# A change to a kernel

A Trainium2 kernel in raw Bass. Each change is traced through the code before it is run; then its result is given, and at the end why.

## The inputs

From the reference program:

~~~python
D_MODEL = 1024
BATCH = 1
SEQ = 2048
DEPTH = 1
CHUNK = 64
EPS = 1e-6
NEG = -1e30
A_HEADS = 8
A_KV_HEADS = 2
A_HEAD_DIM = 64
A_WINDOW = 128
A_WIN_CHUNKS = A_WINDOW // CHUNK
B_HEADS = 8
B_HEAD_DIM = 64
B_KV_RANK = 128
IDX_HEADS = 8
IDX_DIM = 64
TOPK_MAX = 256
Q_BLOCK = 128
REL_BUCKETS = 32
REL_MAX_DIST = 128
N_BIAS_HEADS = A_HEADS + B_HEADS
D_FF = ((-(-8 * D_MODEL // 3)) + 255) // 256 * 256
A_Q_W = A_HEADS * A_HEAD_DIM
A_KV_W = A_KV_HEADS * A_HEAD_DIM
B_Q_W = B_HEADS * B_HEAD_DIM
IDX_Q_W = IDX_HEADS * IDX_DIM
SPLITS = [A_Q_W, A_KV_W, A_KV_W, B_Q_W, B_KV_RANK, IDX_Q_W, IDX_DIM, IDX_HEADS, D_MODEL, D_MODEL]
D_IN = sum(SPLITS)
kernel_name = "hybrid_swa_sink_dsa_gated_trunk"
_drawn_inputs = setup_inputs
def setup_inputs(seed: int = 0) -> dict:
    key = jax.random.key(seed)
    ks = jax.random.split(key, 20)
    f32 = jnp.float32
    def nrm(k, shape, scale):
        return jax.random.normal(k, shape, f32) * scale
    def gain(k, shape):
        return 1.0 + 0.02 * jax.random.normal(k, shape, f32)
    return {
        "x": jax.random.normal(ks[0], (BATCH, SEQ, D_MODEL), f32),
        "norm1_g": gain(ks[1], (DEPTH, D_MODEL)),
        "w_in": nrm(ks[2], (DEPTH, D_MODEL, D_IN), D_MODEL ** -0.5),
        "rel_bias": nrm(ks[3], (REL_BUCKETS, N_BIAS_HEADS), 0.5),
        "sinks": nrm(ks[4], (DEPTH, A_HEADS), 0.5),
        "kv_norm_g": gain(ks[5], (DEPTH, B_KV_RANK)),
        "w_uk": nrm(ks[6], (DEPTH, B_KV_RANK, B_HEAD_DIM), B_KV_RANK ** -0.5),
        "w_uv": nrm(ks[7], (DEPTH, B_KV_RANK, B_HEAD_DIM), B_KV_RANK ** -0.5),
        "w_branch_a": nrm(ks[8], (DEPTH, A_Q_W, D_MODEL), A_Q_W ** -0.5),
        "w_branch_b": nrm(ks[9], (DEPTH, B_Q_W, D_MODEL), B_Q_W ** -0.5),
        "w_out": nrm(ks[10], (DEPTH, D_MODEL, D_MODEL), D_MODEL ** -0.5),
        "norm2_g": gain(ks[11], (DEPTH, D_MODEL)),
        "w_ffn_gate": nrm(ks[12], (DEPTH, D_MODEL, D_FF), D_MODEL ** -0.5),
        "w_ffn_up": nrm(ks[13], (DEPTH, D_MODEL, D_FF), D_MODEL ** -0.5),
        "w_ffn_down": nrm(ks[14], (DEPTH, D_FF, D_MODEL), D_FF ** -0.5),
        "norm_f_g": gain(ks[15], (D_MODEL,)),
    }
def setup_inputs(seed=0):
    import zlib
    import numpy as np
    out = dict(_drawn_inputs(seed))
    spreads = {}
    factors = {'norm1_g': 5.125, 'sinks': 8.0, 'kv_norm_g': 8.0, 'norm2_g': 3.851, 'norm_f_g': 2.862}
    for name, (base, spread) in spreads.items():
        noise = np.random.default_rng([zlib.crc32(name.encode()), seed]).standard_normal(out[name].shape)
        drawn = base * np.exp(spread * noise) if base else spread * noise
        out[name] = __import__('jax').numpy.asarray(drawn.astype(out[name].dtype))
    for name, factor in factors.items():
        out[name] = (out[name] * factor).astype(out[name].dtype)
    return out
~~~

## The kernel

This version passes the check below. Parts that the changes do not touch are left out, as marked.

~~~python
import numpy as np
import concourse.bass as bass
from concourse import mybir
from contextlib import ExitStack
P = 128
ROWS = 512
JT = ROWS // P
HEADS, HD = 8, 64
KVH = 2
NEG = -1e30
EPS = 1e-6
LOWEST = -3e38
# ... lines 13 to 20 left out
    def made(self, sem, key, by=1):
        self.now[sem.name] = self.now.get(sem.name, 0) + by
        self.seen[(sem.name, key)] = self.now[sem.name]
        return by
    def n(self, sem, key):
        return self.known.get((sem.name, key), 1)
def trunk_program(nc, io, known):
# ... lines 28 to 30 left out
    SEQ, D = x.shape[1], x.shape[2]
    DFF = io["w_ffn_gate"].shape[2]
    NB = SEQ // ROWS
    KT = D // P
# ... lines 35 to 40 left out
    n, made = C.n, C.made
    w_in = io["w_in"][0]
    COL = dict(aq=0, ak=512, av=640, bq=768, lat=1280, iq=1408, ikw=1920, gate=1992)
    with ExitStack() as ctx:
# ... lines 45 to 65 left out
        G1, G2 = (new(s, [P, KT], f32) for s in ("G1", "G2"))
# ... lines 67 to 92 left out
        HThi, HTlo = at("HThi", [P, KT, ROWS], f32r, r3), at("HTlo", [P, KT, ROWS], f32r, r3 + 16384)
# ... lines 94 to 122 left out
        OTB = at("OTB", [P, ET, ROWS], f32, r3)
        SCD = at("SCD", [P, JT, SEQ], f32, rX)
        EQD = at("EQD", [P, JT, 2 * SEQ], bf16, rX)
        CSD = at("CSD", [P, SEQ], f32, rX + 32768)
        MASK = at("MASK", [P, JT, SEQ], bf16, rK)
        OThi = [at(f"OThi{i}", [P, ET, ROWS], f32r, r1 + 16384 * i) for i in range(2)]
        OTlo = [at(f"OTlo{i}", [P, ET, ROWS], f32r, r1 + 8192 + 16384 * i) for i in range(2)]
        XH = at("XH", [P, JT, D], f32, r1)
        X1 = at("X1", [P, JT, D], f32, r1 + 16384)
        SL = at("SL", [P, 2, ROWS], f32, r1)
        SQJ = at("SQJ", [P, ROWS], bf16, rO)
        GFB = at("GFB", [P, D], f32, r3 + 12288)
        H2hi, H2lo = at("H2hi", [P, KT, ROWS], f32r, rQ), at("H2lo", [P, KT, ROWS], f32r, rM)
        GL = at("GL", [P, 2, 2, ROWS], f32, rM)
        M1 = at("M1", [P, 2, ROWS], f32, rM + 8192)
        MGhi, MGlo = at("MGhi", [P, KT, ROWS], f32r, r3), at("MGlo", [P, KT, ROWS], f32r, r3 + 16384)
        FFhi, FFlo = at("FFhi", [P, SLOTS, ROWS], f32r, r3), at("FFlo", [P, SLOTS, ROWS], f32r, r3 + 16384)
        BANK = [ctx.enter_context(nc.psum_tensor(f"BANK{i}", [P, ROWS], f32)) for i in range(4)]
        LP = [ctx.enter_context(nc.psum_tensor(f"LP{i}", [P, LGW], f32)) for i in range(2)]
        def sem(name):
            return ctx.enter_context(nc.semaphore(name))
        ident_in, const_in, ones_set = sem("ident_in"), sem("const_in"), sem("ones_set")
        ftab_ready, ftab_out, tab_in, taba_ready = (sem(s) for s in ("ftab_ready", "ftab_out", "tab_in", "taba_ready"))
        wu_hi, wu_ready = sem("wu_hi"), sem("wu_ready")
        w_in_sem = [sem(f"w_loaded{i}") for i in range(2)]
        w_hi, w_split = sem("w_hi"), sem("w_split")
        bank_full, logits_full, trans_full = sem("bank_full"), sem("logits_full"), sem("trans_full")
        x_in = [sem(f"x_in{j}") for j in range(JT)]
        xr_in = [sem(f"xr_in{j}") for j in range(JT)]
        ss_ready, x_scaled, sq_ready = sem("ss_ready"), sem("x_scaled"), sem("sq_ready")
        var_ready, std_ready, rinv_ready = sem("var_ready"), sem("std_ready"), sem("rinv_ready")
        h_ready, h_hi, h_split = sem("h_ready"), sem("h_hi"), sem("h_split")
        q_hi, q_ready = sem("q_hi"), sem("q_ready")
        k_hi, k_ready, kw_ready, iw_ready = sem("k_hi"), sem("k_ready"), sem("kw_ready"), sem("iw_ready")
        lat_ready, lat_norm, lat_hi, lat_split = sem("lat_ready"), sem("lat_norm"), sem("lat_hi"), sem("lat_split")
        v_hi, v_ready, vat_ready, carried = sem("v_hi"), sem("v_ready"), sem("vat_ready"), sem("carried")
        kat_ready = sem("kat_ready")
        q_out = [sem(f"q_out{i}") for i in range(2)]
        ak_out, va_out, kb_out, vb_out, sc_out = (sem(s) for s in ("ak_out", "va_out", "kb_out", "vb_out", "sc_out"))
        a_in, b_in, sc_in = sem("a_in"), sem("b_in"), sem("sc_in")
        relu_ready, score_added, score_ready = sem("relu_ready"), sem("score_added"), sem("score_ready")
        topk_step, dropped, mask_ready = sem("topk_step"), sem("dropped"), sem("mask_ready")
        threshold_set, tiles_counted = sem("threshold_set"), sem("tiles_counted")
        found_ready, tile_signed, big_set, root_loaded = sem("found_ready"), sem("tile_signed"), sem("big_set"), sem("root_loaded")
# ... lines 167 to 172 stand in the diff
        pt_hi, pt_ready = sem("pt_hi"), sem("pt_ready")
        o_step, o_ready, ot_ready = sem("o_step"), sem("o_ready"), sem("ot_ready")
        oh_ready, os_ready = sem("oh_ready"), sem("os_ready")
        gated, merged, m_hi, m_split = sem("gated"), sem("merged"), sem("m_hi"), sem("m_split")
        silu_ready, ff_ready, ff_hi, ff_split = (sem(s) for s in ("silu_ready", "ff_ready", "ff_hi", "ff_split"))
        rows_added, rows_squared = sem("rows_added"), sem("rows_squared")
        rows_normed = [sem(f"rows_normed{i}") for i in range(2)]
        gf_in, y_ready = sem("gf_in"), sem("y_ready")
        out_done = [sem(f"out_done{j}") for j in range(JT)]
        LOW4 = [t[:, h * ROWS:(h + 1) * ROWS] for t in LP for h in range(2)]
        TP = [t.rearrange("p (e q) -> p e q", e=4) for t in BANK[1:4]]
        def bank(key):
            return BANK[C.known.get(("bank use", key), 0) % 4]
        def low_bank(key):
            return LOW4[C.known.get(("low use", key), 0) % 4]
        def rows_bank(stage, b, half, j):
            return (bank if half else low_bank)((*stage, b, half, j))
        def rows_job(stage, b, half, q, j):
            return (*stage, b, half, q) if j == JT - 1 else (*stage, b, half, q, j)
        def scores_bank(u, c):
            return low_bank(("lg", u)) if u[0:2] == (0, "b") else logits((u, c))
        def branch_bank(b, m, s):
            return (bank if m > 1 or s else low_bank)(("br", b, m, s))
        def logits(key):
            return LP[(n(logits_full, key) - 1) % 2]
        def trans(key):
            return TP[(n(trans_full, key) - 1) % 3]
        def weights(w, rows, c0, width=P):
            return w[rows[0] * P:(rows[-1] + 1) * P, c0:c0 + width].rearrange("(k p) c -> p k c", p=P)
        def proj_jobs(b, kind, tiles, width=P):
            return [((kind, b, m), weights(w_in, range(KT), COL[kind] + m * P, width)) for m in range(tiles)]
        def ffn_jobs(b, part):
            jobs = []
            for i in part:
                jobs.append((("fg", b, i), weights(io["w_ffn_gate"][0], range(KT), i * P)))
                jobs.append((("fu", b, i), weights(io["w_ffn_up"][0], range(KT), i * P)))
            return jobs + row_jobs(("fd", part[0]), b, io["w_ffn_down"][0], part)
        def row_jobs(stage, b, w, part):
            return [(rows_job(stage, b, half, q, JT - 1), weights(w, part[2 * q:2 * q + 2], half * ROWS, ROWS))
                    for half in range(D // ROWS) for q in range(len(part) // 2)]
        def projections(b):
            jobs = proj_jobs(b, "iq", ET) + proj_jobs(b, "ikw", 1, HD + HEADS) + proj_jobs(b, "lat", 1)
            jobs += proj_jobs(b, "av", 1) + proj_jobs(b, "ak", 1) + proj_jobs(b, "aq", ET) + proj_jobs(b, "bq", ET)
            return jobs + proj_jobs(b, "gate", 2 * KT)
        BRANCHES = [(m + i, s) for m in range(0, KT, 2) for s in range(2) for i in range(2)]
        def output_jobs(b):
            jobs = []
            for m in range(0, KT, 2):
                for s, w in enumerate(("w_branch_a", "w_branch_b")):
                    jobs.append((("br", b, m + 1, s), weights(io[w][0], range(ET), m * P, 2 * P)))
            jobs += row_jobs(("wo",), b, io["w_out"][0], range(KT))
# ... lines 224 to 228 left out
        SECOND += [("gate", m) for m in range(2 * KT)]
# ... lines 230 to 235 left out
        def units(b, kind):
            return [(b, kind, j, h) for j in range(JT) for h in range(0, HEADS, 4 if kind == "a" else 1)]
# ... lines 238 to 242 left out
        def chunks_of(u):
            b, kind, j, _ = u
            return [(0, LGW)] if kind == "a" else chunks(key_tiles(b, kind, j)[0] * P)
# ... lines 246 to 248 left out
        def pair_heads(b, kind, p):
            items = units(b, kind)
# ... lines 251 to 269 left out
        def mask_times(b):
            times = [first_at(b, "a", p) - 6 for p in range(PAIRS)]
            for p in range(PAIRS):
                steps = 2 * len(chunks_of(pair_heads(b, "b", p)[0][1]))
# ... lines 274 to 277 left out
        def score_times(b):
            times = [first_at(b, "a", p) - 9 for p in range(PAIRS)]
            masks, ring, k = mask_times(b)[PAIRS:], 2 if b else 4, 0
            for p in range(PAIRS):
                for _, u, _ in pair_heads(b, "b", p):
                    for c, w in chunks_of(u):
# ... lines 284 to 289 left out
        def exp_times(b):
            times = [first_at(b, "a", p) - 4 for p in range(PAIRS)]
            for p in range(PAIRS):
                i, count = first_at(b, "b", p), len(groups(b, "b", p))
                times += [i - (4 if count > 3 else 3), i - 2]
                if len(chunks_of(pair_heads(b, "b", p)[0][1])) > 1:
# ... lines 296 to 333 left out
        def _(sp):
# ... lines 335 to 344 left out
            def spill_queries(key):
# ... lines 346 to 349 left out
                sp.dma_start(io["qsp"]["ab".index(kind[0]), b, m], QS[r][:, :, :].bitcast(f32).rearrange("p s r -> p (s r)")
                             ).then_inc(q_out[r], 16)
            def spill(key):
                kind, b, m = key
                rows = slice(b * ROWS, (b + 1) * ROWS)
                if kind == "iq" and m == 0 and b + 1 < NB:
                    sp.wait_ge(bank_full, n(bank_full, ("xt", b, KT - 1)))
# ... lines 357 to 377 left out
                if kind == "gate" and m == 2 * KT - 1 and 0 < b < NB - 1:
# ... lines 379 to 401 left out
            def load_queries(b, kind, i):
                s, q = a_in if kind == "a" else b_in, QH[kind][:, 4 * i:4 * i + 4, :].bitcast(f32)
                made(s, (b, 3 + i), 16)
                sp.dma_start(q.rearrange("p (m s) r -> p m (s r)", s=2),
                             io["qsp"]["ab".index(kind), b, 2 * i:2 * i + 2].rearrange("m p c -> p m c")).then_inc(s, 16)
# ... lines 407 to 418 left out
            def first_attention(t):
                if t == 22:
                    load_tables()
                if t == 23:
                    sp.wait_ge(mask_ready, n(mask_ready, (0, JT - 1)))
                    sp.wait_ge(bank_full, n(bank_full, ("iwt", NB - 1)))
                    sp.wait_ge(va_out, n(va_out, NB - 1))
                    for i in range(3):
                        load_window(0, i)
                if t == 24:
                    sp.wait_ge(kb_out, n(kb_out, (NB - 1, 1)))
                    sp.wait_ge(vb_out, n(vb_out, NB - 1))
                    load_keys(0, 2)
                if t == 28:
                    sp.wait_ge(logits_full, n(logits_full, ("idx",) + score_units(NB - 1)[-1][0:4]))
                    load_queries(0, "a", 0)
                    load_queries(0, "a", 1)
                if t == 29:
                    load_keys(0, 0)
                    load_keys(0, 1)
                    spill_scores(NB - 1, 0)
                if t == 30:
                    spill_scores(NB - 1, 1)
                if t == 31:
                    spill_scores(NB - 1, 2)
                if t == 32:
                    spill_scores(NB - 1, 3)
                    load_queries(0, "b", 0)
                    load_queries(0, "b", 1)
            load_x(0)
            LAG, PROJ = 6, NB * len(projections(0))
            for i, (key, src) in enumerate(JOBS):
                k, width = src.shape[1], src.shape[2]
                if LAG <= i < PROJ:
                    spill(JOBS[i - LAG][0])
                if 10 <= i < 26:
                    write_table(i - 10)
                first_attention(i - PROJ + len(projections(NB - 1)))
                if i >= 2:
                    sp.wait_ge(w_split, i - 1)
                if width > P:
                    raw = WRAW[i % 2][:, :, :].rearrange("p (k s) c -> p k (s c)", k=k)
                else:
                    raw = WRAW[i % 2][:, 0:k, 0:width]
# ... lines 463 to 468 stand in the diff
                        load_scores(b + 1, key[2] // 2)
                    late = [(f, b, m) for m in (FT - 2, FT - 1) for f in ("fg", "fu")] + [("fd", LAST, b, 0, q) for q in range(2)]
                    if key in late:
                        k = late.index(key)
                        if k == 0:
                            sp.wait_ge(mask_ready, n(mask_ready, (b + 1, JT - 1)))
                        (load_window if k < 3 else load_keys)(b + 1, k % 3)
                    if key in (("fd", LAST, b, 0, 2), ("fd", LAST, b, 1, 0)):
                        sp.wait_ge(bank_full, n(bank_full, ("fu", b, FT - 1)))
                        load_queries(b + 1, "a", key[3])
                    if key in (("fd", LAST, b, 1, 1), ("fd", LAST, b, 1, 2)):
                        load_queries(b + 1, "b", key[4] - 1)
                if key == ("fg", b, LAST + 2):
                    sp.wait_ge(bank_full, n(bank_full, rows_job(("fd", PARTS[-2][0]), b, 1, len(PARTS[-2]) // 2 - 1, JT - 1)))
                    made(gf_in, b, 16)
                    sp.dma_start(GFB[:, :], io["norm_f_g"].partition_broadcast(P)).then_inc(gf_in, 16)
                if key == ("fd", LAST, b, 1, len(PARTS[-1]) // 2 - 1):
                    for j in range(JT):
                        sp.wait_ge(y_ready, n(y_ready, (b, j)))
                        sp.dma_start(out[0, b * ROWS + j * P:b * ROWS + (j + 1) * P, :], X1[:, j, :]).then_inc(out_done[j], 16)
            for j in range(JT):
                sp.wait_ge(out_done[j], 16 * NB)
        @block.gpsimd
        def _(pool):
            def attend(b, first_job):
                def add_sink(i):
                    u = units(b, "a")[i]
                    h0 = u[3]
                    pool.wait_ge(masked, n(masked, (u, 0)))
                    nc.gpsimd.tensor_tensor(SN[:, i % 4, :], SINK[:, h0:h0 + 4], MX[:, i % 4, :], ALU.subtract
                                            ).then_inc(sink_ready, made(sink_ready, u))
                def whole_sums(kind, q):
                    j, hs = q // 2, slice(4 * (q % 2), 4 * (q % 2) + 4)
                    if kind == "b" and len(chunks_of(units(b, "b")[4 * q])) == 1:
                        return
                    last = (b, "a", 2 * q + 1) if kind == "a" else (units(b, "b")[4 * q + 3], 1)
                    pool.wait_ge(probs, n(probs, last))
                    nc.gpsimd.tensor_tensor(RS[:, j, hs], RS[:, j, hs], ES[:, j, hs], ALU.add
                                            ).then_inc(sums_whole, made(sums_whole, (b, kind, q)))
                if b == 0:
                    pool.wait_ge(ident_in, 16)
                    nc.gpsimd.tensor_tensor(FOLD[:, :], IDENT[:, 0:HD], IDENT[:, HD:P], ALU.add).then_inc(fold_set, 1)
                for i in range(FIRST, len(all_groups(b)) + AFTER):
                    for kind, q in QUADS:
                        if i == quad_end(b, kind, q):
                            whole_sums(kind, q)
                    for u in range(PAIRS // 2):
                        if i == first_at(b, "a", 2 * u + 1) - 6:
                            add_sink(u)
                    if i == first_at(b, "b", 0):
                        split(first_job)
                        split(first_job + 1)
            def split(i):
                src = JOBS[i][1]
                k, width = (src.shape[1], src.shape[2]) if src.shape[2] <= P else (SLOTS, P)
                raw = WRAW[i % 2][:, 0:k, 0:width]
                hi, lo = WHI[i % 2][:, 0:k, 0:width], WLO[i % 2][:, 0:k, 0:width]
                pool.wait_ge(w_in_sem[i % 2], 16 * (i // 2 + 1))
# ... lines 527 to 531 left out
            for i, (key, _) in enumerate(JOBS):
                if key[0] == "br" and key[2:] == (1, 0):
                    attend(key[1], i)
                if key[0] != "br" or key[2] > 1:
                    split(i)
        @block.tensor
        def _(pe):
# ... lines 539 to 572 left out
            def branch(b, m, s, beside=None):
# ... lines 574 to 576 left out
                for c in range(2):
                    dst = take("bank" if m or s else "low", *((m_split, (b, m + c)) if s else (gated, (b, m + c, s))),
                               ("br", b, m + c, s))
# ... lines 580 to 588 left out
                    last.then_inc(bank_full, made(bank_full, ("br", b, m + c, s)))
# ... lines 590 to 697 left out
            def attend(b):
                def queries_keys():
                    pe.wait_ge(a_in, n(a_in, (b, 4)))
                    for u in units(b, "a"):
# ... lines 702 to 704 left out
                        dst = take("logits", masked, (u, 0))
# ... lines 706 to 717 left out
                    for u in units(b, "b"):
# ... lines 719 to 721 left out
                        for c, w in chunks_of(u):
                            dst = take("logits", masked, (u, c)) if b else take("low", masked, (u, c), ("lg", u))
# ... lines 724 to 756 left out
                    for e, t in enumerate(groups(b, kind, p)[g]):
                        v = VA[:, first + t - b * JT + 1, p // 2 % 2, :] if kind == "a" else VB[:, t, :]
                        nc.tensor.matmul(dst, v, PThi[r][:, 2 * e:2 * e + 2, :].rearrange("p h q -> p (h q)"),
                                         start=(t == 0), stop=False, skip_group_check=True)
                        last = nc.tensor.matmul(dst, v, PTlo[r][:, 2 * e:2 * e + 2, :].rearrange("p h q -> p (h q)"),
                                                start=False, stop=(t == tiles - 1), skip_group_check=True)
                    last.then_inc(values_done, made(values_done, key))
                def turn_back(kind, q):
                    dst = take("trans", o_ready, (b, kind, q)).rearrange("p e q -> p (e q)")
                    pe.wait_ge(x_copied, n(x_copied, (b, kind, q)))
                    for h in range(4):
                        last = nc.tensor.matmul(dst[:, h * HD:(h + 1) * HD], XV[q % 2][:, h, :], FOLD[:, :], start=True, stop=True,
                                                skip_group_check=True)
                    last.then_inc(trans_full, made(trans_full, ("x", b, kind, q)))
                def out_transposes(kind, j):
                    dst = take("trans", ot_ready, (b, kind, j))
                    pe.wait_ge(o_ready, n(o_ready, (b, kind, 2 * j)))
                    pe.wait_ge(o_ready, n(o_ready, (b, kind, 2 * j + 1)))
                    for e in range(ET):
                        last = nc.tensor.transpose(dst[:, e, :], ON[j % 2][:, 2 * e:2 * e + 2, :].rearrange("p h d -> p (h d)"),
                                                   IDENT[:, :])
                    last.then_inc(trans_full, made(trans_full, ("on", b, kind, j)))
                seq = all_groups(b)
                scores = queries_keys()
                drained("low")
                for i in range(FIRST, -2):
                    for _ in range(due(score_times(b), i)):
                        next(scores)
                    yield
                drained("bank")
                pe.wait_ge(fold_set, 1)
                for i in range(-2, len(seq)):
                    if 0 <= i + 2 < len(seq):
                        transposes(*seq[i + 2])
                    for _ in range(due(score_times(b), i)):
                        next(scores)
                    if i >= 0:
                        values(*seq[i])
                    for kind, q in QUADS:
                        if i == quad_end(b, kind, q) + 1:
                            turn_back(kind, q)
                        if q % 2 and i == quad_end(b, kind, q) + 5:
                            out_transposes(kind, q // 2)
                drained("logits")
# ... lines 801 to 807 stand in the diff
                drained("trans")
            for b in range(NB):
                project(b)
            ahead = [iter(())]
            for b in range(NB):
                for _ in ahead[0] if b else attend(b):
                    pass
                for m in range(0, KT, 2):
                    for s in range(2):
                        if m or s:
                            branch(b, m, s)
                rows(("wo",), b, MGhi, MGlo, range(KT), m_split)
                def turn(tiles):
                    dst = [take("low", h_split, (b, 1, k), ("x2t", b, k)) for k in tiles]
                    for j in range(JT):
                        if tiles[0] == 0:
                            pe.wait_ge(rows_normed[j % 2], n(rows_normed[j % 2], (b, j)))
                        for d, k in zip(dst, tiles):
                            last = nc.tensor.transpose(d[:, j * P:(j + 1) * P], XH[:, j, k * P:(k + 1) * P], IDENT[:, :])
                            if j == JT - 1:
                                last.then_inc(bank_full, made(bank_full, ("x2t", b, k)))
                def turn_more(s):
                    if s < 4:
                        turn([s + 4])
                turn([0, 1, 2, 3])
                for part in PARTS:
                    for i in part:
                        if i == 0:
                            job(H2hi, H2lo, (silu_ready, (b, i)), ready=(h_split, (b, 1)), beside=turn_more)
                        else:
                            job(H2hi, H2lo, (silu_ready, (b, i)))
                        job(H2hi, H2lo, (ff_split, (b, i)))
                    if part is PARTS[-1] and b + 1 < NB:
                        ahead[0] = attend(b + 1)
                        rows(("fd", part[0]), b, FFhi, FFlo, part, ff_split, ahead[0])
                    else:
                        rows(("fd", part[0]), b, FFhi, FFlo, part, ff_split)
        @block.scalar
        def _(act):
            SCALE = HD ** -0.5
            def full(key):
                act.wait_ge(bank_full, n(bank_full, key))
                return bank(key)
            def root(which):
# ... lines 852 to 894 left out
            def attend(b):
                def exps():
# ... lines 897 to 909 left out
                        yield
                    for p in range(PAIRS):
                        heads = pair_heads(b, "b", p)
                        if p % 4 == 0:
                            act.wait_ge(o_ready, n(o_ready, (b, "a", p // 2 + 1)))
                        for s in range(len(chunks_of(heads[0][1]))):
                            for i, u, _ in heads:
                                _, _, j, h0 = u
                                c, cw = chunks_of(u)[s]
                                act.wait_ge(negmax, n(negmax, u))
                                lg, slot = LGB[b][i % LGRING[b]][:, c:c + cw], i % LGRING[b]
                                nc.scalar.activation(lg, lg, ACT.Exp, bias=NMB[:, slot, 0:1],
                                                     accum_out=(ES if s else RS)[:, j, h0:h0 + 1]).then_inc(probs, made(probs, (u, s)))
                                yield
                def x_copy(kind, q):
                    act.wait_ge(values_done, n(values_done, last_group(b, kind, 2 * q + 1)))
                    if QUADS.index((kind, q)) >= 2:
                        act.wait_ge(trans_full, n(trans_full, ("x", b) + QUADS[QUADS.index((kind, q)) - 2]))
                    nc.scalar.copy(XV[q % 2][:, :, :].rearrange("p h q -> p (h q)"), BANK[0][:, :]
                                   ).then_inc(x_copied, made(x_copied, (b, kind, q)))
                def out_copy(kind, j):
                    ot = OTA if kind == "a" else OTB
                    act.wait_ge(trans_full, n(trans_full, ("on", b, kind, j)))
                    nc.scalar.copy(ot[:, :, j * P:(j + 1) * P], trans(("on", b, kind, j))[:, :, :]
                                   ).then_inc(ot_ready, made(ot_ready, (b, kind, j)))
                seq = all_groups(b)
                probabilities_ = exps()
                free = 14 if b > 1 else 11
                for i in range(FIRST, len(seq) + AFTER):
                    if i == -2:
                        yield
                    if 0 <= i < len(seq):
                        key = (b,) + seq[i]
                        r, w = (n(pt_hi, key) - 1) % 3, 2 * len(groups(*key[0:3])[key[3]])
                        act.wait_ge(trans_full, n(trans_full, key))
                        if i >= 3:
                            act.wait_ge(values_done, n(values_done, (b,) + seq[i - 3]))
                        nc.scalar.copy(PThi[r][:, 0:w, :], trans(key)[:, 0:w, :]).then_inc(pt_hi, made(pt_hi, key))
                    for q in range(1, PAIRS // 2, 2):
                        for kind in KINDS:
                            if i == quad_end(b, kind, q) + 8:
                                out_copy(kind, q // 2)
                    for _ in range(due(exp_times(b), i)):
                        next(probabilities_)
# ... lines 954 to 975 stand in the diff
                for _, j, h, c, w in score_units(b):
                    key = (b, j, h, c)
                    g = n(relu_ready, key) - 1
                    if g >= 2:
                        act.wait_ge(score_added, g - 1)
                    act.wait_ge(logits_full, n(logits_full, ("idx",) + key))
                    nc.scalar.activation(RB[:, g % 2, 0:w], logits(("idx",) + key)[:, 0:w], ACT.Relu
                                         ).then_inc(relu_ready, made(relu_ready, key))
                    yield
            def counts(b):
                if len(searched(b)) > 2:
                    yield
                for it in range(STEPS):
                    act.wait_ge(threshold_set, first_step[b] + it + 1)
                    for j in search_halves(b)[1]:
                        w = width_of(b, j)
                        nc.scalar.activation(mask_of(b)[:, j, 0:w], found_at(b, j)[:, 0:w], ACT.Sign,
                                             bias=THR[:, j:j + 1].bitcast(f32), accum_out=CNT[:, j:j + 1]
                                             ).then_inc(tiles_counted, 1)
                    yield
                def signs(j):
                    w = width_of(b, j)
                    if j == searched(b)[0]:
                        act.wait_ge(found_ready, n(found_ready, b))
                    nc.scalar.activation(mask_of(b)[:, j, 0:w], found_at(b, j)[:, 0:w], ACT.Sign, bias=THR[:, j:j + 1].bitcast(f32),
                                         scale=-1.0, accum_out=CNT[:, j:j + 1]).then_inc(tile_signed, made(tile_signed, (b, j)))
                signs(searched(b)[0])
                yield
                for j in searched(b):
                    if j + 1 < JT:
                        signs(j + 1)
                    yield
                    w = width_of(b, j)
                    act.wait_ge(dropped, n(dropped, (b, j)))
                    nc.scalar.activation(mask_of(b)[:, j, 0:w], equal_at(b, j)[:, 0:w], ACT.Relu, bias=BIG[:, 0:1], scale=NEG
                                         ).then_inc(mask_ready, made(mask_ready, (b, j)))
                    yield
            pt_last = [None, None]
            act.wait_ge(big_set, 1)
            early = counts(0)
            def project(b):
                rows = slice(b * ROWS, (b + 1) * ROWS)
                for k in range(KT):
                    act.wait_ge(bank_full, n(bank_full, ("xt", b, k)))
# ... lines 1020 to 1032 left out
                for s, (kind, m) in enumerate(SECOND):
# ... lines 1034 to 1052 left out
                    elif kind == "gate":
                        bk = full(("gate", b, m))
                        g = b * KT + m // 2
# ... lines 1056 to 1059 left out
                        act.dma_start(io["gates"][b, m], GS[:, m % 2, :]).then_inc(gate_out[m % 2], 16)
# ... lines 1061 to 1087 left out
            for b in range(NB):
                if b == 0:
                    for r in range(2):
                        act.wait_ge(gate_out[r], 16 * NB * KT)
# ... lines 1092 to 1101 left out
                for m in range(KT):
                    act.wait_ge(merged, n(merged, (b, m)))
                    nc.scalar.copy(MGhi[:, m, :], branch_bank(b, m, 1)[:, :]).then_inc(m_hi, made(m_hi, (b, m)))
                    if m + 2 < KT:
                        load_gate(b, m + 2, 0)
                        load_gate(b, m + 2, 1)
                act.wait_ge(bank_full, n(bank_full, ("br", b, KT - 1, 1)))
# ... lines 1109 to 1143 left out
                for k in range(KT):
# ... lines 1145 to 1173 left out
        def _(dve):
# ... lines 1175 to 1292 left out
            def attend(b):
                def masks():
                    for p in range(PAIRS):
# ... lines 1296 to 1306 left out
                        if e0:
                            last.then_inc(masked, made(masked, (u, 0)))
                            dve.wait_ge(masked, n(masked, (u, 0)))
# ... lines 1310 to 1314 left out
                    for p in range(PAIRS):
# ... lines 1316 to 1323 left out
                        for i, u, _ in pair_heads(b, "b", p):
                            j, slot = u[2], i % LGRING[b]
                            for s, (c, cw) in enumerate(chunks_of(u)):
                                dve.wait_ge(logits_full, n(logits_full, (u, c)))
                                if s:
                                    dve.wait_ge(masked, n(masked, (u, 0)))
                                nc.vector.tensor_tensor_reduce(
                                    LGB[b][slot][:, c:c + cw], scores_bank(u, c)[:, 0:cw], mask_of(b)[:, j, c:c + cw], 1.0,
                                    MXB[:, slot, 0:1] if s else LOWEST, ALU.subtract, ALU.max, MXB[:, slot, s:s + 1]
                                    ).then_inc(masked, made(masked, (u, c)))
                                if s + 1 == len(chunks_of(u)):
                                    dve.wait_ge(masked, n(masked, (u, c)))
# ... lines 1336 to 1349 left out
                def invert(kind, q):
                    j, hs = q // 2, slice(4 * (q % 2), 4 * (q % 2) + 4)
                    if kind == "a" or len(chunks_of(units(b, "b")[4 * q])) > 1:
# ... lines 1353 to 1358 left out
                seq = all_groups(b)
                maxima = masks()
                free = 14 if b > 1 else 11
                for i in range(FIRST, len(seq) + AFTER):
                    if i == -2:
                        yield
                    if 0 <= i < len(seq):
                        key = (b,) + seq[i]
# ... lines 1367 to 1408 left out
            def project(b):
                for k in range(KT):
# ... lines 1411 to 1457 left out
                        dve.wait_ge(lat_hi, n(lat_hi, b))
                        nc.vector.tensor_tensor(LTlo[:, :], LT[:, :], LThi[:, :].bitcast(f32), ALU.subtract
                                                ).then_inc(lat_split, made(lat_split, b))
                    if s == KVSLOT:
                        bk = full(("kb", b))
                        dve.wait_ge(k_hi, n(k_hi, (b, "kb", 0)))
                        nc.vector.tensor_tensor(KBSlo[:, :], bk[:, :], KBShi[:, :].bitcast(f32), ALU.subtract
                                                ).then_inc(k_ready, made(k_ready, (b, "kb", 0)))
                        bk = full(("vb", b))
                        dve.wait_ge(v_hi, n(v_hi, (b, "vb", 0)))
                        nc.vector.tensor_tensor(VBS[:, :, HD:P], bk[:, 0:JT * HD].rearrange("p (j d) -> p j d", d=HD),
                                                VBS[:, :, 0:HD].bitcast(f32), ALU.subtract
                                                ).then_inc(v_ready, made(v_ready, (b, "vb", 0)))
                    for _ in range(score_share(b, s)):
                        next(todo)
                    if b + 1 < NB and s == 13:
                        scaled = scaled_rows(b + 1)
                        next(scaled)
                    if b + 1 < NB and 16 <= s <= 19:
                        next(scaled)
                    if b + 1 == NB and s == len(SECOND) - 2:
                        dve.wait_ge(tab_in, 32)
                        for h in range(HEADS):
                            nc.vector.tensor_tensor(TABA[:, h, :], TABA[:, h, :], BANDM[:, :], ALU.add).then_inc(taba_ready, 1)
            for _ in scaled_rows(0):
                pass
            dve.wait_ge(const_in, n(const_in, 9))
            dve.wait_ge(wu_hi, 2)
            nc.vector.tensor_tensor(WUKlo[:, :], WU[:, 0:2 * HD], WUKhi[:, :].bitcast(f32), ALU.subtract).then_inc(wu_ready, 1)
            nc.vector.tensor_tensor(WUVlo[:, :], WU[:, 2 * HD:3 * HD], WUVhi[:, :].bitcast(f32), ALU.subtract
                                    ).then_inc(wu_ready, 1)
            for b in range(NB):
                project(b)
            for _ in early:
                pass
            for b in range(NB):
                if b == 0:
                    dve.wait_ge(sc_out, n(sc_out, (NB - 1, JT - 1)))
                    dve.wait_ge(taba_ready, HEADS)
                    ahead = [attend(0)]
                for _ in ahead[0]:
                    pass
                found = search(b + 1) if b + 1 < NB else iter(())
                def look(phase, part=None, at_=0):
# ... lines 1502 to 1508 stand in the diff
                        if m >= 2:
                            dve.wait_ge(merged, n(merged, (b, m - 2)))
                        nc.vector.tensor_tensor(M1[:, m % 2, :], bk[:, :], GL[:, m % 2, s, :], ALU.mult
                                                ).then_inc(gated, made(gated, (b, m, s)))
                        continue
                    nc.vector.tensor_tensor(bk[:, :], bk[:, :], GL[:, m % 2, s, :], ALU.mult).then_inc(gated, made(gated, (b, m, s)))
                    dve.wait_ge(gated, n(gated, (b, m, s)))
                    nc.vector.tensor_tensor(bk[:, :], bk[:, :], M1[:, m % 2, :], ALU.add).then_inc(merged, made(merged, (b, m)))
                    dve.wait_ge(m_hi, n(m_hi, (b, m)))
                    nc.vector.tensor_tensor(MGlo[:, m, :], bk[:, :], MGhi[:, m, :].bitcast(f32), ALU.subtract
                                            ).then_inc(m_split, made(m_split, (b, m)))
                def add_row(stage, before, half, q, j):
                    dve.wait_ge(bank_full, n(bank_full, rows_job(stage, b, half, q, j)))
                    if before is None:
                        dve.wait_ge(xr_in[j], n(xr_in[j], b))
                    else:
                        dve.wait_ge(rows_added, n(rows_added, (b, before, half, j)))
                    c = X1[:, j, half * ROWS:(half + 1) * ROWS]
                    nc.vector.tensor_tensor(c, rows_bank(stage, b, half, j)[:, :], c, ALU.add
                                            ).then_inc(rows_added, made(rows_added, (b, stage, half, j)))
                def half_mean(stage, which):
                    dve.wait_ge(rows_squared, n(rows_squared, (b, stage, 0, JT - 1)))
                    nc.vector.tensor_scalar(SQC[:, :], SQA[:, :], 1.0 / D, EPS, ALU.mult, ALU.add
                                            ).then_inc(var_ready, made(var_ready, (b, which)))
                def inverse(which, j):
                    dve.wait_ge(std_ready, n(std_ready, (b, which, j)))
                    nc.vector.reciprocal(SS[:, j:j + 1], SS[:, j:j + 1]).then_inc(rinv_ready, made(rinv_ready, (b, which, j)))
                look("wo")
                for j in range(JT):
                    add_row(("wo",), None, 0, KT // 2 - 1, j)
                look("wo")
                half_mean(("wo",), 1)
                for j in range(JT + 1):
                    if j < JT:
                        add_row(("wo",), None, 1, KT // 2 - 1, j)
                    if j:
                        inverse(1, j - 1)
                        if j % 2:
                            dve.wait_ge(rinv_ready, n(rinv_ready, (b, 1, j - 1)))
                            nc.vector.tensor_scalar(XH[:, j - 1, :], X1[:, j - 1, :], SS[:, j - 1:j], None, ALU.mult
                                                    ).then_inc(rows_normed[0], made(rows_normed[0], (b, j - 1)))
                for k in range(KT):
                    dve.wait_ge(h_hi, n(h_hi, (b, 1, k)))
# ... lines 1552 to 1611 left out
def build(nc, shapes, known):
    f32 = mybir.dt.float32
    io = {name: nc.dram_tensor(f"in_{name}", shape, f32, kind="ExternalInput").ap() for name, shape in shapes.items()}
    io["out"] = nc.dram_tensor("out_0", shapes["x"], f32, kind="ExternalOutput").ap()
    io["ft"] = nc.dram_tensor("ft", (2 * HEADS, P, FTW), f32).ap()
    seq, d = shapes["x"][1:]
    blocks, tiles = seq // ROWS, seq // P
    io["gates"] = nc.dram_tensor("gates", (blocks, 2 * d // P, P, ROWS), f32).ap()
    io["qsp"] = nc.dram_tensor("qsp", (2, blocks, HEADS // 2, P, 2 * ROWS), f32).ap()
    io["akd"] = nc.dram_tensor("akd", (2, P, KVH, seq), f32).ap()
    io["vad"] = nc.dram_tensor("vad", (P, tiles, KVH * P), f32).ap()
    io["kbd"] = nc.dram_tensor("kbd", (2, P, seq), f32).ap()
    io["vbd"] = nc.dram_tensor("vbd", (P, tiles, P), f32).ap()
    io["scd"] = nc.dram_tensor("scd", (blocks, JT, P, seq), f32).ap()
# ... lines 1626 to 1637 left out
~~~

## The check

Each version is built for the chip and then run in the instruction-level simulator with its race detector on. The run must end, and the outputs must be finite and agree with the reference within bounds. A version can fail by a data race, a semaphore race, a deadlock, NaN or inf, wrong values, a read of memory that it has not written, or a refusal by the build. The simulator fills memory that was never written with NaN and refuses most reads of bytes that still belong to an earlier tile.

## Change 1, to the kernel above

~~~diff
--- before.py
+++ after.py
@@ -167,6 +167,7 @@
         gate_ready = sem("gate_ready")
         gate_out = [sem(f"gate_out{i}") for i in range(2)]
         gate_in = [[sem(f"gate_in{i}{s}") for s in "ab"] for i in range(2)]
+        gate_first = [[sem(f"gate_first{i}{s}") for s in "ab"] for i in range(2)]
         masked, negmax, probs, values_done = sem("masked"), sem("negmax"), sem("probs"), sem("values_done")
         x_copied, sink_ready, sums_whole = sem("x_copied"), sem("sink_ready"), sem("sums_whole")
         inverted, fold_set = sem("inverted"), sem("fold_set")
@@ -463,6 +464,13 @@
                 sp.dma_start(raw, src).then_inc(w_in_sem[i % 2], 16)
                 b = key[2] if key[0] == "fd" else key[1]
                 LAST = PARTS[-1][0]
+                if key == ("br", b, 1, 1):
+                    last = units(b, "b")[-1]
+                    sp.wait_ge(masked, n(masked, (last, chunks_of(last)[-1][0])))
+                    for m in range(2):
+                        for s in range(2):
+                            made(gate_first[m][s], b, 16)
+                            sp.dma_start(GL[:, m, s, :], io["gates"][b, s * KT + m]).then_inc(gate_first[m][s], 16)
                 if b + 1 < NB:
                     if key[0] == "br" and key[3] and key[2] < KT:
                         sp.wait_ge(bank_full, n(bank_full, ("br", b, 0, 0)))
@@ -801,7 +809,7 @@
                 def tail(s):
                     if s == 1:
                         turn_back("b", PAIRS // 2 - 1)
-                    if s == 6:
+                    if s == 4:
                         out_transposes("b", JT - 1)
                 branch(b, 0, 0, tail)
                 drained("values")
@@ -954,22 +962,14 @@
                     for kind, q in QUADS:
                         if i == quad_end(b, kind, q) + 2:
                             x_copy(kind, q)
-                    if i == len(seq) - 2:
-                        load_gates(b)
                     e = i - end_at(b, "b", free) - 1
                     if 0 <= e < ET:
                         act.wait_ge(trans_full, n(trans_full, last_group(b, "b", free)))
                         split_head(b, 0, e)
             def load_gate(b, m, s):
-                if m >= 2:
-                    act.wait_ge(gated, n(gated, (b, m - 2, s)))
+                act.wait_ge(gated, n(gated, (b, m - 2, s)))
                 act.dma_start(GL[:, m % 2, s, :], io["gates"][b, s * KT + m]).then_inc(gate_in[m % 2][s], 16)
                 made(gate_in[m % 2][s], (b, m), 16)
-            def load_gates(b):
-                act.wait_ge(masked, n(masked, (units(b, "b")[-1], chunks_of(units(b, "b")[-1])[-1][0])))
-                for m in range(2):
-                    for s in range(2):
-                        load_gate(b, m, s)
             def split_head(b, s, e):
                 nc.scalar.copy(OThi[s][:, e, :], (OTA, OTB)[s][:, e, :]).then_inc(oh_ready, made(oh_ready, (b, s, e)))
             def relus(b):
@@ -1502,7 +1502,10 @@
                     for _ in range(search_slots(phase, part, at_)):
                         next(found, None)
                 for m, s in BRANCHES:
-                    dve.wait_ge(gate_in[m % 2][s], n(gate_in[m % 2][s], (b, m)))
+                    if m < 2:
+                        dve.wait_ge(gate_first[m][s], n(gate_first[m][s], b))
+                    else:
+                        dve.wait_ge(gate_in[m % 2][s], n(gate_in[m % 2][s], (b, m)))
                     dve.wait_ge(bank_full, n(bank_full, ("br", b, m, s)))
                     bk = branch_bank(b, m, s)
                     if s == 0:
~~~

### Trace

1. The diff, hunk by hunk.
- Four new semaphores, `gate_first[m][s]`.
- SP: at job `("br", b, 1, 1)`, after its weight DMA, a wait on the last `masked` of block b, then four DMAs `gates[b, s * KT + m]` into `GL[:, m, s, :]` for m, s in 0..1.
- PE: in `tail`, `out_transposes("b", JT - 1)` moves from s == 6 to s == 4; it touches trans banks, `o_ready`, `ot_ready`, `ON`.
- ACT: the `load_gates(b)` call at `i == len(seq) - 2` and its body go; `load_gate` always waits `gated (b, m - 2, s)`.
- DVE: branches with m < 2 wait `gate_first[m][s]`, the others `gate_in`.

2. Semaphore supply. The listed semaphores add up to about 111; four more give about 115. The Trainium skill gives 256 per core (Architecture). The growth fits even with the runtime's own set aside.

3. Names on SP. The job key comes from `(("br", b, m + 1, s), ...)` with m = 0, so `("br", b, 1, 0)` and `("br", b, 1, 1)` exist once per block. For such a key `b = key[1]`. `units`, `chunks_of`, `GL` and `masked` are in the enclosing scope. The new loop variables m, s and `last` do not overwrite `i`, `key` or `LAST`. Operands: `GL[:, m, s, :]` is [128, 512] f32 and `io["gates"][b, x]` is (P, ROWS) f32: no cast, legal on the SP queue. Indices reach KT + 1 = 9 of 16.

4. Are the right gates read in the right slots? DVE reads `GL[:, m % 2, s, :]`; for m = 0, 1 this is slot m, filled by SP from `s * KT + m`, the same source as the removed call.

5. Counts. `gate_first[m][s]` gains 16 per block under key b: 16, 32, 48, 64 for b = 0..3. `made(..., b, 16)` records that and DVE waits `n(gate_first[m][s], b)`. `gate_in[m % 2][s]` now gains 16 for m = 2, 4, 6 (or 3, 5, 7): 48 per block. `n` takes its values from `made`, so block 0 waits 16, 32, 48 and block 1 begins at 64. The unwaited m < 2 keys are no longer asked for.
Can two increments on one semaphore overlap? `gate_in` for m = 4 is issued after `gated (b, 2, s)`, which follows DVE's wait for m = 2. For m = 2, `gated (b, 0, s)` comes after all of block b - 1's waits in DVE order. `gate_first` for b + 1 is issued after `masked` of b + 1's last unit; that is traced on DVE after block b's branches, because the attention generator of b + 1 starts no earlier than the MLP of b. One DMA in flight per semaphore, as the DMA page of the Trainium skill advises.

6. Does the new SP wait deadlock? It needs the last unit of block b masked, hence all of b's loads. For b = 0: `len(projections)` is 4+1+1+1+1+4+4+16 = 32, so `first_attention(32)` runs at i = PROJ, the job `("br", 0, 1, 0)`. Loads for t = 22..32 are issued before i = PROJ + 1. For b = 1: windows, keys and queries are issued at the late `fg`/`fu`/`fd` jobs of block 0, up to `("fd", LAST, 0, 1, 2)`, all before `("br", 1, 1, 0)`. For b = 3 the same with block 2.
Pool matters too: its `attend` runs `split(first_job)` and `split(first_job + 1)` at `first_at(b, "b", 0)`, in the middle of attention, and waits for both weights. Job `first_job + 1` is exactly `("br", b, 1, 1)`; its `sp.dma_start(raw, src)` precedes the new wait. Its own `w_split` wait is i - 1 = PROJ, met by the jobs before. So Pool does not wait on SP's stalled part. `load_scores(b + 1, 0)` comes after and already waited `bank_full ("br", b, 0, 0)`, later than the new wait. No cycle.

7. Who else uses the bytes of `GL`? It is at `rM`, 8192 bytes; `M1` is at `rM + 8192`; `H2lo` covers 16384 from `rM`. The placement of attention buffers there is left out. A 16384-byte query buffer of kind "b" fits the pattern: `load_queries(b + 1, "b", ...)` comes after the last `fu` is through with `H2lo`. Its readers are PE score matmuls. `masked` of the last chunk waits `logits_full (u, c)` of the last PE score, and PE completes matmuls in order, so those reads are over.
Could `H2lo` of block b - 1 still be read? Its matmuls are the `fg`/`fu` jobs, earlier in PE order than the last score of block b: also over.
Did ACT's program order protect something the wait does not? In the old code the load came at `len(seq) - 2`, while PE transposes for `seq[-1]` could still be in flight, as ACT had waited only for `seq[-2]`. So the last-pair logits buffers cannot sit under `GL` in the passing version. An older buffer read by ACT there remains unseen; the printed lines show none.

8. DRAM `gates`: ACT wrote them with `gate_out`, and ACT alone waits `gate_out[r] >= 16 * NB * KT`, a wait SP lacks. Is SP's read ordered? After that wait ACT runs the exps of block 0 and increments `probs`. DVE writes `LGB[b][i % LGRING[b]]` for 32 units in a ring of fewer slots, so the last unit's write has to follow the transposes of earlier units, which read what ACT's exps wrote. The slot-reuse wait itself is in left-out DVE lines, but reuse demands it. Thus `masked` of the last unit follows ACT's `gate_out` wait, and SP inherits the order. Total per r: 2·KT gates per block over two sems gives NB·KT DMAs of 16: complete.

9. Reuse of GL slots by ACT. `load_gate(b, 2, s)` writes slot 0 after `gated (b, 0, s)`, and that DVE read came after `gate_first[0][s]`, so SP's write is complete. The remaining printed calls have m + 2 >= 2, so the dropped `if m >= 2` changes nothing. No printed call of `load_gates` remains; unseen lines are not guessed at.

10. What went with the removed `masked` wait on ACT? ACT already waits `negmax` of every unit before its exp, and `negmax` follows `masked`. DVE formerly learned ACT's progress through `gate_in`; its `M1` write needs only PE's query reads to be over, which its own `logits_full` waits give.

11. PE tail. At s == 1 `turn_back("b", 7)`, at s == 4 `out_transposes("b", 3)`, waiting `o_ready (b, "b", 6)` and 7. Does `o_ready` 7 need anything PE issues at steps 4 or 5? It needs the turned-back X (step 1), and the sums, which ACT accumulates, Pool adds where there is a second chunk, and DVE inverts. None of them waits for `("br", b, 0, 0)` before that. The relative order of the two trans takes is unchanged, so bank rotation is too. `branch(b, 0, 0)` accumulates in low banks (`LP`), while transposes write `BANK[1:4]`: no shared zero region. Whether s takes the value 4 lies in left-out lines 580-588; s runs past it to 6, with 1 used too, and with 2 × ET steps it is the first step of c = 1. The change only makes PE wait earlier.

12. Weighing. No fault is found. The riskiest new access is SP's DMA into `GL` together with its read of `gates`; it is closed by `sp.wait_ge(masked, n(masked, (last, chunks_of(last)[-1][0])))`, placed after the weight DMA that Pool needs. The residual risk is an unseen user of `rM`. The forecast is a pass.

Verdict before the run: it passes the check (chance of passing: 87 in 100).

### Result

The version passed the check. It also gave the right result on a Trainium2 chip.

## Why change 1 passed

A near version deadlocked:

~~~text
DeadlockException: Deadlock detected!
simulate(): machine quiescent with 8 timeline(s) still parked — deadlock:
  Core 0: DVE waits for ACT, ACT waits for DVE.
  Core 0: DVE is stuck at I-29750 (EventSemaphore, just before kernel.py:1509): gate_in0a (Sem173) is 32 and must be >= 80. ACT I-25111 (DMACopy, kernel.py:969) would add 16, but comes 1 instruction after I-25109, where ACT is stuck; 13 more instructions would add to it.
  Core 0: ACT is stuck at I-25109 (TensorCopy, kernel.py:1102): merged (Sem194) is 2 and must be >= 3. DVE I-29760 (TensorTensor, kernel.py:1514) would add 1, but comes 6 instructions after I-29750, where DVE is stuck; 29 more instructions would add to it.
[cut]
~~~

From that version to this one:

~~~diff
--- before.py
+++ after.py
@@ -168,4 +168,5 @@
         gate_out = [sem(f"gate_out{i}") for i in range(2)]
         gate_in = [[sem(f"gate_in{i}{s}") for s in "ab"] for i in range(2)]
+        gate_first = [[sem(f"gate_first{i}{s}") for s in "ab"] for i in range(2)]
         masked, negmax, probs, values_done = sem("masked"), sem("negmax"), sem("probs"), sem("values_done")
         x_copied, sink_ready, sums_whole = sem("x_copied"), sem("sink_ready"), sem("sums_whole")
@@ -464,4 +465,11 @@
                 b = key[2] if key[0] == "fd" else key[1]
                 LAST = PARTS[-1][0]
+                if key == ("br", b, 1, 1):
+                    last = units(b, "b")[-1]
+                    sp.wait_ge(masked, n(masked, (last, chunks_of(last)[-1][0])))
+                    for m in range(2):
+                        for s in range(2):
+                            made(gate_first[m][s], b, 16)
+                            sp.dma_start(GL[:, m, s, :], io["gates"][b, s * KT + m]).then_inc(gate_first[m][s], 16)
                 if b + 1 < NB:
                     if key[0] == "br" and key[3] and key[2] < KT:
@@ -479,10 +487,4 @@
                     if key in (("fd", LAST, b, 1, 1), ("fd", LAST, b, 1, 2)):
                         load_queries(b + 1, "b", key[4] - 1)
-                if key == ("br", b, 3, 0):
-                    sp.wait_ge(masked, n(masked, (units(b, "b")[-1], chunks_of(units(b, "b")[-1])[-1][0])))
-                    for m in range(2):
-                        for s in range(2):
-                            made(gate_in[m][s], (b, m), 16)
-                            sp.dma_start(GL[:, m, s, :], io["gates"][b, s * KT + m]).then_inc(gate_in[m][s], 16)
                 if key == ("fg", b, LAST + 2):
                     sp.wait_ge(bank_full, n(bank_full, rows_job(("fd", PARTS[-2][0]), b, 1, len(PARTS[-2]) // 2 - 1, JT - 1)))
@@ -1501,5 +1503,8 @@
                         next(found, None)
                 for m, s in BRANCHES:
-                    dve.wait_ge(gate_in[m % 2][s], n(gate_in[m % 2][s], (b, m)))
+                    if m < 2:
+                        dve.wait_ge(gate_first[m][s], n(gate_first[m][s], b))
+                    else:
+                        dve.wait_ge(gate_in[m % 2][s], n(gate_in[m % 2][s], (b, m)))
                     dve.wait_ge(bank_full, n(bank_full, ("br", b, m, s)))
                     bk = branch_bank(b, m, s)
~~~

The easiest place to break is the bookkeeping of `gate_in`. `made` keeps one running count per semaphore, in the order in which the program is traced. The SP program, for all four blocks, is traced before ACT's. This rule comes from the code, and the message's numbers confirm it.

In the near version SP called `made(gate_in[m][s], (b, m), 16)` once per block, so the recorded count reached 64 before ACT's first `load_gate`. ACT's load for (0, 2) was therefore recorded as 80. At run time only SP's block 0 load and ACT's m = 2 load had come: 32. This is the message's `gate_in0a` "is 32 and must be >= 80". DVE stopped there, so `merged` stayed at 2. ACT needed 3 before its next gate load: a cycle. The total also agrees: 4 SP and 12 ACT loads make 16, less 2 done is 14, the named one plus 13.

The passing version has `made(gate_first[m][s], b, 16)` and `dve.wait_ge(gate_first[m][s], n(gate_first[m][s], b))`. Each semaphore now has one issuer, whose trace order is its run order: 16 to 64 on `gate_first`, 48 per block on `gate_in`. The near version also issued the loads at `("br", b, 3, 0)`. The message does not point to that placement; its effect alone was not run.

The trace in hindsight. The forecast was right. Step 5 decided it: it counted `gate_first` and `gate_in` apart and found 16, 32, 48 for block 0, then 64. It did not say that `made` counts in trace order, SP before ACT, which is why one shared semaphore fails. 

Steps 7 and 10 rested on the unprinted layout at `rM`, step 8 on an unprinted slot-reuse wait, and step 11 on the unprinted calls of `tail`. The simulator pass settles these doubts for the race detector and the values. The correct chip run shows one good result, not the ordering.

To carry over. To carry over, then: when loads on one semaphore move to another engine and wait values come from a count kept while tracing engine by engine, check that the traced order of all its increments equals their run order; a semaphore per issuer, with one DMA in flight per semaphore, keeps that.
